# A change to a kernel

A Trainium2 kernel in raw Bass. Each change is traced through the code before it is run; then its result is given, and at the end why.

## The inputs

From the reference program:

~~~python
D_MODEL = 1024
BATCH = 1
SEQ = 256
DEPTH = 1
MEM_LEN = 256
MOBA_HEADS = D_MODEL // 128
MOBA_HEAD_DIM = 64
MOBA_WIDTH = MOBA_HEADS * MOBA_HEAD_DIM
MOBA_BLOCK = 256
MOBA_TOPK = 3
MOBA_Q_CHUNK = 32
GLA_HEADS = 4
GLA_VAL_DIM = (D_MODEL // 2) // GLA_HEADS
GLA_KEY_DIM = GLA_VAL_DIM // 2
GLA_K_WIDTH = GLA_HEADS * GLA_KEY_DIM
GLA_V_WIDTH = GLA_HEADS * GLA_VAL_DIM
GLA_GATE_RANK = 16
GLA_GATE_TEMP = 16.0
GLA_CHUNK = 64
MIX_WIDTH = MOBA_WIDTH + GLA_V_WIDTH
IN_SPLITS = (MOBA_WIDTH, MOBA_WIDTH, MOBA_WIDTH, GLA_K_WIDTH, GLA_K_WIDTH, GLA_V_WIDTH, GLA_V_WIDTH, GLA_GATE_RANK)
IN_WIDTH = 3 * MOBA_WIDTH + 2 * GLA_K_WIDTH + 2 * GLA_V_WIDTH + GLA_GATE_RANK
XATTN_HEADS = 4
XATTN_HEAD_DIM = D_MODEL // XATTN_HEADS
D_FF = 4 * D_MODEL
LN_EPS = 1e-5
RMS_EPS = 1e-6
DEEPNORM_ALPHA = (2.0 * DEPTH) ** 0.25
DEEPNORM_BETA = (8.0 * DEPTH) ** -0.25
kernel_name = "hymba_moba_gla_deepnorm_layer"
_drawn_inputs = setup_inputs
def setup_inputs(seed: int = 0) -> dict:
    key = jax.random.key(seed)
    ks = jax.random.split(key, 32)
    f32 = jnp.float32
    def nrm(k, shape, fan_in, gain=1.0):
        return jax.random.normal(k, shape, f32) * (gain * fan_in ** -0.5)
    L = DEPTH
    b = DEEPNORM_BETA
    in_gains = (1.0, 1.0, b, 1.0, 1.0, b, 1.0, 1.0)
    pieces = [nrm(ks[10 + i], (L, D_MODEL, w), D_MODEL, g) for i, (w, g) in enumerate(zip(IN_SPLITS, in_gains))]
    w_in = jnp.concatenate(pieces, axis=-1)
    xkv = jnp.concatenate([nrm(ks[20], (L, D_MODEL, D_MODEL), D_MODEL), nrm(ks[21], (L, D_MODEL, D_MODEL), D_MODEL, b)], axis=-1)
    return {
        "x": jax.random.normal(ks[0], (BATCH, SEQ, D_MODEL), f32),
        "mem": jax.random.normal(ks[1], (BATCH, MEM_LEN, D_MODEL), f32),
        "w_in": w_in,
        "w_gate_up": nrm(ks[2], (L, GLA_GATE_RANK, GLA_K_WIDTH), GLA_GATE_RANK),
        "b_gate": 0.1 * jax.random.normal(ks[3], (L, GLA_K_WIDTH), f32),
        "gla_norm_g": 1.0 + 0.02 * jax.random.normal(ks[4], (L, GLA_VAL_DIM), f32),
        "w_mix_o": nrm(ks[5], (L, MIX_WIDTH, D_MODEL), MIX_WIDTH, b),
        "ln1_g": 1.0 + 0.02 * jax.random.normal(ks[6], (L, D_MODEL), f32),
        "ln1_b": 0.02 * jax.random.normal(ks[7], (L, D_MODEL), f32),
        "w_xq": nrm(ks[8], (L, D_MODEL, D_MODEL), D_MODEL),
        "w_xkv": xkv,
        "w_xo": nrm(ks[9], (L, D_MODEL, D_MODEL), D_MODEL, b),
        "ln2_g": 1.0 + 0.02 * jax.random.normal(ks[22], (L, D_MODEL), f32),
        "ln2_b": 0.02 * jax.random.normal(ks[23], (L, D_MODEL), f32),
        "w_ff1": nrm(ks[24], (L, D_MODEL, D_FF), D_MODEL, b),
        "w_ff2": nrm(ks[25], (L, D_FF, D_MODEL), D_FF, b),
        "ln3_g": 1.0 + 0.02 * jax.random.normal(ks[26], (L, D_MODEL), f32),
        "ln3_b": 0.02 * jax.random.normal(ks[27], (L, D_MODEL), f32),
    }
def setup_inputs(seed=0):
    import zlib
    import numpy as np
    out = dict(_drawn_inputs(seed))
    spreads = {}
    factors = {'w_gate_up': 2.839,
     'b_gate': 7.089,
     'gla_norm_g': 25.296,
     'ln1_g': 2.716,
     'ln1_b': 2.861,
     'ln2_g': 7.664,
     'ln2_b': 7.863,
     'ln3_g': 7.821,
     'ln3_b': 8.73}
    for name, (base, spread) in spreads.items():
        noise = np.random.default_rng([zlib.crc32(name.encode()), seed]).standard_normal(out[name].shape)
        drawn = base * np.exp(spread * noise) if base else spread * noise
        out[name] = __import__('jax').numpy.asarray(drawn.astype(out[name].dtype))
    for name, factor in factors.items():
        out[name] = (out[name] * factor).astype(out[name].dtype)
    return out
~~~

## The kernel

This version passes the check below. Parts that the changes do not touch are left out, as marked.

~~~python
from contextlib import ExitStack
import numpy as np
import concourse.bass as bass
from concourse import mybir
D = 1024
S = 256
P = 128
HA, DA = 8, 64
HG, DK, DV = 4, 64, 128
CHUNK = 64
RANK = 16
HX, DX = 4, 256
F = 4 * D
# ... lines 14 to 32 left out
S_PRODUCTS = {"P1": ("A11", "B11"), "P2": ("A12", "B21"), "P3": ("S4", "B22"), "P4": ("A22", "T4"),
              "P5": ("S1", "T1"), "P6": ("S2", "T2"), "P7": ("S3", "T3")}
P_BANK = {"P1": 0, "P2": 3, "P3": 2, "P4": 1, "P5": 4, "P6": 5, "P7": 6}
UP_BANK = [7, 6]
ORDER = ["P1", "P2", "P7", "P3", "P5", "P6", "P4"]
FIRST_ORDER = ["P1", "P2", "P4", "P5", "P6", "P7", "P3"]
# ... lines 39 to 44 stand in the diff
    return sum(KINDS[v] != "L" for v in range(p + 1))
def shape_constants():
    c = np.zeros((P, N_CONST), np.float32)
    c[:, C_ID:C_ID + P] = np.eye(P)
    q, k = np.arange(P)[:, None], np.arange(S)[None, :]
    c[:, C_DIST:C_DIST + P] = np.where(k[:, :P] <= q, k[:, :P] - q, MASKED)
# ... lines 51 to 56 left out
CHUNKS = [
    ("w_in", "cols", QG), ("w_in", "cols", QA), ("w_in", "cols", KA), ("w_in", "cols", VA),
    ("w_in", "cols", VG), ("w_in", "cols", RG),
    ("w_xkv", "cols", 0), ("w_xkv", "cols", 512), ("w_xkv", "cols", 1024),
    ("w_mix_o", "rows", 0), ("w_mix_o", "rows", 512),
    ("w_xkv", "cols", 1536),
    ("w_xq", "cols", 0), ("w_xq", "cols", 512),
# ... lines 64 to 118 left out
def build(nc, x, lead, memT, w_in, w_glr, w_gate_up, b_gate, gla_norm_g, w_mix_o, ln1_g, ln1_b, w_xq, w_xkv,
# ... lines 120 to 125 left out
    with ctx:
        def sb(name, shape, dt=f32):
            return ctx.enter_context(nc.sbuf_tensor(name, shape, dt))
        def sem(name):
            return ctx.enter_context(nc.semaphore(name))
# ... lines 131 to 137 left out
        X = sb("X", [P, 2, D])
# ... lines 139 to 153 left out
        stats = sb("stats", [P, 3, 2, 2, 6])
        mv = sb("mv", [P, 3, 2, 2])
        vareps = sb("vareps", [P, 3, 2, 1])
        rstd = sb("rstd", [P, 3, 2, 1])
# ... lines 158 to 208 left out
        mem_lo_pieces = [shared("probs", 512 * h, 512 * h + 512) for h in range(HX)] \
            + [shared("probsT", m * D + c * 512, m * D + (c + 1) * 512) for c in range(2) for m in range(2)]
# ... lines 211 to 218 left out
            .rearrange("p b (m t s) -> p b m t s", m=2, t=2)
        flatB = actB[:].rearrange("p r k s -> p (r k s)")
        blocks = [flatB[:, 0:1792], flatB[:, 1792:3584], shared("probsT", 0, 1792)]
        sums_w = probs[:, 0:2048]
        down_hi = [again[:, at["values"]:at["values"] + 3584], w_hi[:, 0].rearrange("p h n -> p (h n)")[:, 0:3584]]
        down_lo = [again[:, at["values"] + 3584:at["values"] + 7168],
# ... lines 225 to 230 stand in the diff
        wglr_thrice = wglr[:].unsqueeze(2).to_broadcast([P, 8, 3, RANK])
        def level_mask(n):
            return const[:, C_MASK + n * P:C_MASK + (n + 1) * P].bitcast(i32)
        bank = [ctx.enter_context(nc.psum_tensor(f"bank{b}", [P, 512], f32)) for b in range(8)]
        bank_full = [sem(f"bank_full{b}") for b in range(8)]
        bank_free = [sem(f"bank_free{b}") for b in range(8)]
# ... lines 237 to 240 left out
        wglr_zeroed, wglr_hi, wglr_lo = map(sem, ("wglr_zeroed", "wglr_hi", "wglr_lo"))
        wgu_hi, wgu_lo, glr_hi = map(sem, ("wgu_hi", "wgu_lo", "glr_hi"))
# ... lines 243 to 245 left out
        wglr_in, wgu_in, const_in, masks_in = map(sem, ("wglr_in", "wgu_in", "const_in", "masks_in"))
        small_in, x_in = sem("small_in"), sem("x_in")
        ln_in = [sem(f"ln_in{n}") for n in range(3)]
        out_done = sem("out_done")
        dve_link, act_link, pool_link = sem("dve_link"), sem("act_link"), sem("pool_link")
        zabs_done, softplus_done, cum_done = map(sem, ("zabs_done", "softplus_done", "cum_done"))
        reset_done, att_zeroed, headsel_done, half_done = map(sem, ("reset_done", "att_zeroed", "headsel_done", "half_done"))
        lev_q_zeroed = sem("lev_q_zeroed")
        bias_done, score_done, exp_done, prob_done = map(sem, ("bias_done", "score_done", "exp_done", "prob_done"))
# ... lines 255 to 258 left out
        expo_done, decay_done, lev_done, qkdiag_done = map(sem, ("expo_done", "decay_done", "lev_done", "qkdiag_done"))
        ssq_done, meansq_done, rms_done, glao_done = map(sem, ("ssq_done", "meansq_done", "rms_done", "glao_done"))
        var_done, rstd_done, ln_done = map(sem, ("var_done", "rstd_done", "ln_done"))
# ... lines 262 to 264 left out
        cneg_done, cexp_done, cprob_done = map(sem, ("cneg_done", "cexp_done", "cprob_done"))
# ... lines 266 to 270 left out
        up_hi, up_lo, up_full, up_free = map(sem, ("up_hi", "up_lo", "up_full", "up_free"))
        down_raw_hi, down_raw_lo = sem("down_raw_hi"), sem("down_raw_lo")
        t3_in = [sem(f"t3_in{r}") for r in range(2)]
        t2_made, t1_t4_made, wsum_hi, wsum_lo = map(sem, ("t2_made", "t1_t4_made", "wsum_hi", "wsum_lo"))
        halves_added, relu_done, hidden_done, asum_made = map(sem, ("halves_added", "relu_done", "hidden_done", "asum_made"))
# ... lines 276 to 279 left out
        pair_used, product_done, p1_copied, corner_done = map(sem, ("pair_used", "product_done", "p1_copied", "corner_done"))
        corner_full, corner_mid = sem("corner_full"), sem("corner_mid")
        s3_s1_made, s2_made = sem("s3_s1_made"), sem("s2_made")
        def wait_full(eng, name):
            b, before = FILL[name]
            eng.wait_ge(bank_full[b], before + 1)
            return bank[b]
# ... lines 287 to 306 left out
        block_order = [n for c in ("qg", "kg", "qa", "ka") for n in block_order if n.startswith(c)]
        early_raw = raw[:, 0:EARLY, :].rearrange("p u n -> p (u n)").rearrange("p (k n) -> p k n", n=EARLY_ROW)
        def early_part(act_part, w_part, k0, k1, a, b):
            if a < S:
                return act_part[:, k0:k1, :]
            return w_part[:, 0].rearrange("p h (k n) -> p (h k) n", n=512)[:, k0:k1, a - S:b - S]
# ... lines 313 to 318 stand in the diff
            def chunk_source(c, half):
                name, kind, at = CHUNKS[c]
                w = weights[name]
                if kind == "cols":
                    return w[half * 512:(half + 1) * 512, at:at + 512].rearrange("(a p) n -> p a n", p=P)
                return w[at + half * 256:at + (half + 1) * 256, :].rearrange("(a p) n -> p a n", p=P)
            def load(u, src, tiles):
                if u >= RAW:
                    wait_lo(sp, u - RAW)
                sp.dma_start(half_view(u).rearrange("p (a n) -> p a n", a=tiles), src).then_inc(raw_in[u % RAW], 16)
            def load_chunk(c):
                for half in range(2):
                    load(unit(c, half), chunk_source(c, half), 4 if CHUNKS[c][1] == "cols" else 2)
            def load_ln(n):
                g, b = ln_rows[n]
                sp.dma_start(lng, g.partition_broadcast(P)).then_inc(ln_in[n], 16)
                sp.dma_start(lnb, b.partition_broadcast(P)).then_inc(ln_in[n], 16)
            for n, (k0, k1) in enumerate(EARLY_LOADS):
                sp.dma_start(early_raw[:, k0:k1, :].rearrange("p k n -> p (k n)"),
                             lead[:, k0 * EARLY_ROW:k1 * EARLY_ROW]).then_inc(early_in[n], 16)
                if n == WGLR_BEHIND:
                    sp.dma_start(wglr[:].rearrange("p a n -> p (a n)"), w_glr).then_inc(wglr_in, 16)
            load_chunk(1)
            load_chunk(2)
            sp.dma_start(const[:, 0:C_MASK], consts[:, 0:C_MASK]).then_inc(const_in, 16)
            for c in range(3, 6):
                load_chunk(c)
            sp.dma_start(const[:, C_MASK:N_CONST], consts[:, C_MASK:N_CONST]).then_inc(masks_in, 16)
            load(MEM_UNIT, memT.rearrange("(a p) s -> p a s", p=P), 8)
            load_chunk(6)
            sp.dma_start(X[:], x.rearrange("(t p) n -> p t n", p=P)).then_inc(x_in, 16)
# ... lines 350 to 353 left out
            sp.wait_ge(bank_full[FILL["pv1"][0]], FILL["pv1"][1] + 1)
# ... lines 355 to 359 left out
            sp.wait_ge(ln_done, 4)
            load_ln(1)
            for n, (kind, at_pair) in enumerate(FF_UNITS):
                u = unit(C_FF1_0, 1) + 1 + n
                if n < RAW:
                    wait_lo(sp, u - RAW)
                else:
                    was, pair = FF_UNITS[n - RAW]
                    if was == "up":
                        sp.wait_ge(up_lo, pair - 1)
                    else:
                        sp.wait_ge(down_raw_lo, pair + 1)
                        if KINDS[pair] == "S":
                            sp.wait_ge(t1_t4_made, s_rank(pair) + 1)
                if kind == "down":
                    src = w_ff2[at_pair]
                else:
                    src = w_ff1[at_pair] if at_pair < PAIRS else w_ff2[PAIRS - 1]
                sp.dma_start(half_view(u), src).then_inc(raw_in[u % RAW], 16)
            sp.wait_ge(up_lo, PAIRS - 2)
            sp.dma_start(ln3_rows[:, 0:D], ln3_g.partition_broadcast(P)).then_inc(ln_in[2], 16)
# ... lines 381 to 389 stand in the diff
            pool.memset(minus_half[:], -0.5).then_inc(half_done, 1)
            pool.wait_ge(pool_link, 1)
            pool.memset(reset[:, :].rearrange("p (c s) -> p c s", s=CHUNK)[:, :, 0:1], 0.0).then_inc(reset_done, 1)
            pool.memset(headsel[:], 0.0).then_inc(pool_link, 1)
            pool.wait_ge(pool_link, 2)
            pool.memset(headsel[0:64, 0:1], 1.0).then_inc(headsel_done, 1)
# ... lines 396 to 400 left out
            for h in range(HA):
                pool.tensor_scalar(probsT[:, h * 384:(h + 1) * 384], const[:, C_DIST:C_DIST + 384],
                                   SLOPES[h] * DA ** 0.5, None, ALU.mult).then_inc(bias_done, 1)
            for name in ("qg0", "qg1", "kg0", "kg1"):
                wait_out(pool, name)
            pool.tensor_tensor(qkdiag[:], qgT, kgT, ALU.mult).then_inc(qkdiag_done, 1)
# ... lines 407 to 412 left out
            for n in range(len(LEVELS) + 1):
# ... lines 414 to 424 left out
                pool.tensor_tensor(part(lev[n % 2], 0), part(kgT, 0), part(expo[n % 2], 0), ALU.mult).then_inc(lev_done, 1)
                if n == len(LEVELS):
                    pool.tensor_tensor(part(lev[n % 2], 1), part(qgT, 1), part(expo[n % 2], 1), ALU.mult)\
                        .then_inc(lev_done, 1)
                else:
                    for r in range(2):
                        own = slice(64 * r, 64 * r + 64)
# ... lines 432 to 434 left out
                        pool.tensor_tensor(lev_q[n % 2][own, :, r, :].rearrange("p a (b w) -> p a b w", w=w), q, e,
                                           ALU.mult).then_inc(lev_done, 1)
            pool.wait_ge(small_in, 32)
            for t in range(2):
                wait_out(pool, f"rg{t}")
                v = sg[:, t, :].rearrange("p (h n) -> p h n", h=HG)
                pool.tensor_tensor(v, v, gnorm[:, :].unsqueeze(1).to_broadcast([P, HG, DV]), ALU.mult)\
                    .then_inc(gate_done, 1)
            def lo_half(u, half):
                cut = slice(half * 1024, (half + 1) * 1024)
                pool.wait_ge(hi_done, hi_count(u))
                pool.tensor_tensor(w_lo[:, 0, 1, cut], half_view(u)[:, cut], w_hi[:, 0, 1, cut].bitcast(f32),
                                   ALU.subtract).then_inc(pool_lo, 1)
# ... lines 448 to 452 left out
            def inverse_root(n, t, before):
                pool.wait_ge(var_done, 2 * n + before + 1)
                pool.tensor_tensor(rstd[:, n, t, :], vareps[:, n, t, :], minus_half[:, 0:1], ALU.pow)\
                    .then_inc(rstd_done, 1)
            inverse_root(0, 0, 0)
            inverse_root(0, 1, 1)
            pool.wait_ge(ln_done, 4)
            for half in range(2):
                lo_half(unit(12, 1), half)
            def add_b22(q):
                r, u = s_rank(q), ff_unit("down", q)
                pool.wait_ge(raw_in[u % RAW], raw_count(u))
                pool.dma_start(half_view(u)[:, 1536:2048], w_ff2[q, :, 512:1024], accum_op=ALU.add)\
# ... lines 466 to 471 left out
            pool.wait_ge(xT_hi, 6)
            sl = (slice(None), slice(4, 8), slice(0, P))
            pool.tensor_tensor(actA_lo[sl], yT_half, actA_hi[sl].bitcast(f32), ALU.subtract)\
                .then_inc(yT_lo, 1)
            inverse_root(1, 1, 1)
            for q in S_PAIRS[1:]:
# ... lines 478 to 483 stand in the diff
                act.wait_ge(raw_in[u % RAW], raw_count(u))
                if chunk is not None and chunk >= 2:
                    before = chunk - 2
                    if before in ROWS_END:
                        act.wait_ge(rows_used, ROWS_END[before])
                    else:
                        wait_full(act, CHUNK_END[before])
                act.copy(dst, half_view(u)).then_inc(hi_done, 1)
            def hi_half(c, half):
                hi(unit(c, half), w_hi[:, c % 2, half, :], c)
            def evacuate(name, dst, scale=None):
                b = wait_full(act, name)
                if scale is None:
                    return act.copy(dst, b[:, :]).then_inc(freed(name), 1)
                return act.mul(dst, b[:, :], scale).then_inc(freed(name), 1)
            def right(name):
                b = wait_full(act, name)
                dst, scale = block_home[name]
                if scale is None:
                    act.copy(dst, b[:, S:2 * S]).then_inc(right_done, 1)
# ... lines 504 to 506 left out
            act.copy(diag[:], minus_half[:])
            for n, k0, k1, a, b in EARLY_CUTS[1:]:
                act.wait_ge(early_in[n], 16)
                act.copy(early_part(actA_hi, w_hi, k0, k1, a, b), early_raw[:, k0:k1, a:b]).then_inc(early_hi, 1)
                if n == WGLR_BEHIND and b == EARLY_ROW:
                    act.wait_ge(wglr_in, 16)
                    act.wait_ge(wglr_zeroed, 1)
                    act.copy(wglr_parts[:, :, 0:3, 0, :], wglr_thrice).then_inc(wglr_hi, 1)
# ... lines 515 to 519 left out
            act.copy(glrT[:], bank[4][0:6 * RANK, 0:S]).then_inc(glr_hi, 1)
# ... lines 521 to 523 left out
            act.copy(wgu_split[:], wgu[:]).then_inc(wgu_hi, 1)
# ... lines 525 to 548 left out
            def transposed(h):
                b = wait_full(act, f"pt{h}")
                act.copy(probsT[:, h * 384:(h + 1) * 384], b[:, 0:384]).then_inc(freed(f"pt{h}"), 1)
# ... lines 552 to 578 left out
            act.copy(diag[:], b[:, 0:8]).then_inc(freed("diag"), 1)
            hi_half(6, 1)
            exp_r(1)
            def mix(n, name):
# ... lines 583 to 587 left out
                act.copy(dst, b[:, :].rearrange("p (m s) -> p m s", m=dst.shape[1])).then_inc(mix_hi, 1)
            mix(0, "pv0")
            mix(1, "pv1")
            def seed(bank_at, t, c):
                act.mul(bank_at[:, :], X[:, t, c * 512:(c + 1) * 512], ALPHA).then_inc(seeded, 1)
# ... lines 593 to 643 left out
            def piece(k, name=None):
# ... lines 645 to 651 left out
                act.copy(mem_hi_pieces[k], src).then_inc(mem_hi, 1)
# ... lines 653 to 667 left out
            def cq_right(h, m):
                b = wait_full(act, f"xq{h}{m}")
                act.copy(cprobs[:, h, m, :], b[:, S:2 * S]).then_inc(cright_done, 1)
            def cq(h):
                for m in range(2):
                    wait_out(act, f"xq{h}{m}")
                act.copy(cq_hi[:, 2 * h:2 * h + 2, :], cprobs[:, h]).then_inc(cq_hi_done, 1)
# ... lines 675 to 682 left out
            def cT(h):
                b = wait_full(act, f"cpt{h}")
                act.copy(cprobsT_hi[:, h, :, :].rearrange("p m s -> p (m s)"), b[:, :]).then_inc(cT_hi_done, 1)
            def cross(h):
                b = wait_full(act, f"cpv{h}")
                act.copy(actB_hi[:, 2 * h:2 * h + 2, :], b[:, :].rearrange("p (m s) -> p m s", m=2)).then_inc(cross_hi, 1)
# ... lines 689 to 704 left out
            def seed_cross(t):
                act.wait_ge(ln_done, 2 * t + 2)
# ... lines 707 to 725 left out
            def up_high(p):
# ... lines 727 to 732 left out
                act.copy(w_hi[:, 1, p % 2, :], half_view(u)).then_inc(up_hi, 1)
            def down_high(q):
# ... lines 735 to 742 left out
                act.copy(down_hi[q % 2][:, 0:2048], half_view(u)).then_inc(down_raw_hi, 1)
            def first_down_raw():
# ... lines 745 to 747 left out
                act.copy(down_hi[0][:, 0:1536], half_view(u)[:, 0:1536]).then_inc(first_down_hi, 1)
            def first_down_t3():
                act.wait_ge(t3_in[0], 16)
                act.copy(down_hi[0][:, 1536:2048], half_view(ff_unit("down", 0))[:, 1536:2048]).then_inc(down_raw_hi, 1)
            def wsum_high(q):
# ... lines 753 to 760 left out
                act.copy(down_hi[q % 2][:, 2048:3584], sums_w[:, 0:1536]).then_inc(wsum_hi, 1)
            def empty(p, m):
# ... lines 763 to 766 left out
                act.copy(emptied_by[p % 2][:, m], bank[UP_BANK[n] if n < 2 else 7][:, :]).then_inc(up_free, 1)
# ... lines 768 to 774 left out
            def hidden_high(p):
# ... lines 776 to 782 left out
                act.copy(blocks[p % 3][:, 0:width], hidden[p % 2][:, first:first + width]).then_inc(a_hi, 1)
            def first_pieces_high():
                wait_out(act, "ht1")
                act.copy(blocks[0][:, 0:384], hidden[0][:, 128:512]).then_inc(first_a_hi, 1)
            def first_sums_high():
                act.wait_ge(asum_made, 1)
                act.copy(blocks[0][:, 384:896], hidden[0][:, 512:1024]).then_inc(a_hi, 1)
            def first_relu(t):
                wait_full(act, f"hid{t}")
                act.activation(emptied[:, t], bank[FILL[f"hid{t}"][0]][:, :], ACT.Relu).then_inc(freed(f"hid{t}"), 1)
            def seed_product(name, src, scale=ALPHA):
                act.mul(bank[P_BANK[name]][:, :], src, scale).then_inc(seeded, 1)
            def first_hidden(t):
# ... lines 796 to 799 left out
                act.copy(hidden_parts[:, :, :, t, :], b[:, :].rearrange("p (b m s) -> p b m s", b=2, m=2))\
# ... lines 801 to 813 left out
            act.wait_ge(ln_done, 8)
            seed_product("P4", X[:, 0, 512:1024], -ALPHA)
# ... lines 816 to 820 left out
            seed_product("P2", X[:, 1, 512:1024])
# ... lines 822 to 825 left out
            seed_product("P5", X[:, 0, 0:512])
# ... lines 827 to 842 left out
            up_high(PAIRS)
            square(LAST_S + 1)
            hidden_high(LAST_S + 1)
            act.wait_ge(wsum_lo, len(S_PAIRS))
            act.wait_ge(product_done, 1)
            act.copy(first_product, bank[P_BANK["P1"]][:, :]).then_inc(p1_copied, 1)
# ... lines 849 to 854 stand in the diff
            def link(ins):
                chain[0] += 1
                ins.then_inc(dve_link, 1)
                dve.wait_ge(dve_link, chain[0])
            def lo(u, dst, hi_part):
                dve.wait_ge(hi_done, hi_count(u))
                dve.tensor_tensor(dst, half_view(u), hi_part.bitcast(f32), ALU.subtract).then_inc(lo_done, 1)
# ... lines 862 to 866 left out
            for n, (load, k0, k1, a, b) in enumerate(EARLY_CUTS):
# ... lines 868 to 871 left out
                dve.tensor_tensor(early_part(actA_lo, w_lo, k0, k1, a, b), early_raw[:, k0:k1, a:b],
                                  early_part(actA_hi, w_hi, k0, k1, a, b).bitcast(f32), ALU.subtract).then_inc(early_lo, 1)
                if load == WGLR_BEHIND and b == EARLY_ROW:
                    dve.wait_ge(wglr_hi, 1)
                    dve.tensor_tensor(wglr_parts[:, :, 0:3, 1, :], wglr_thrice, wglr_parts[:, :, 0:3, 0, :].bitcast(f32),
                                      ALU.subtract).then_inc(wglr_lo, 1)
            def left(name):
# ... lines 879 to 881 left out
                if scale is None:
                    dve.tensor_tensor(dst, b[:, 0:S], dst, ALU.add).then_inc(freed(name), 1)
                else:
                    dve.scalar_tensor_tensor(dst, b[:, 0:S], scale, dst, ALU.mult, ALU.add).then_inc(freed(name), 1)
            low_rows = slice(2 * RANK, 4 * RANK)
            b = wait_full(dve, "glr")
            dve.wait_ge(glr_hi, 1)
            dve.tensor_tensor(glrT[low_rows, :], b[low_rows, 0:S], glrT[low_rows, :].bitcast(f32), ALU.subtract)\
# ... lines 890 to 893 left out
            low_rows = slice(4 * RANK, 6 * RANK)
            dve.wait_ge(wgu_hi, 1)
            dve.tensor_tensor(wgu_split[low_rows, :], wgu[low_rows, :], wgu_split[low_rows, :].bitcast(f32), ALU.subtract)\
# ... lines 897 to 903 left out
            for f in range(2):
                i = dve.tensor_scalar(zlin[:, f * S:(f + 1) * S], b[:, f * S:(f + 1) * S], bgate[:, f:f + 1], None, ALU.add)
                i.then_inc(freed("z") if f == 1 else dve_link, 1)
            chain[0] += 1
            dve.wait_ge(dve_link, chain[0])
            wait_out(dve, "z")
            dve.scalar_tensor_tensor(zabs, zlin, -1.0, zlin, ALU.mult, ALU.max).then_inc(zabs_done, 1)
            lo_half(2, 1)
            dve.wait_ge(softplus_done, 1)
            link(dve.scalar_tensor_tensor(zlin, zlin, 0.0, zabs, ALU.min, ALU.subtract))
            dve.wait_ge(reset_done, 1)
            dve.tensor_tensor_scan(cum, reset[:], zlin, 0.0, ALU.mult, ALU.add).then_inc(cum_done, 1)
# ... lines 916 to 921 left out
            def score(h):
                b = wait_full(dve, f"score{h}")
                dve.wait_ge(bias_done, h + 1)
                for t, (a, e) in enumerate(((0, P), (P, 3 * P))):
                    i = dve.tensor_tensor_reduce(
                        out=probs[:, h * 384 + a:h * 384 + e], in0=b[:, a:e],
                        in1=probsT[:, h * 384 + a:h * 384 + e], scale=-DA ** -0.5, scalar=3e38,
                        op0=ALU.add, op1=ALU.min, accum_out=negmax[:, 2 * h + t:2 * h + t + 1])
                    i.then_inc(score_done if t == 0 else freed(f"score{h}"), 1)
            def norm(h):
                dve.wait_ge(exp_done, 2 * h + 2)
                link(dve.reciprocal(rsums[:, 2 * h:2 * h + 2], sums[:, 2 * h:2 * h + 2]))
                for t, (a, e) in enumerate(((0, P), (P, 3 * P))):
                    v = probs[:, h * 384 + a:h * 384 + e]
                    dve.tensor_scalar(v, v, rsums[:, 2 * h + t:2 * h + t + 1], None, ALU.mult).then_inc(prob_done, 1)
# ... lines 937 to 950 left out
            def exponents(n):
# ... lines 952 to 956 left out
                if n < len(LEVELS) and LEVELS[n] < CHUNK:
# ... lines 958 to 961 left out
                    link(dve.tensor_tensor(ev[:, :, 0, :], mid, cv[:, :, 0, :], ALU.subtract))
                    dve.tensor_tensor(ev[:, :, 1, :], cv[:, :, 1, :], mid, ALU.subtract).then_inc(expo_done, 1)
# ... lines 964 to 973 left out
                else:
# ... lines 975 to 978 left out
                    dve.tensor_tensor(ev[:, :, 3, :], cv[:, :, 3, :], last(2), ALU.add).then_inc(expo_done, 1)
# ... lines 980 to 992 left out
            def silu(t):
# ... lines 994 to 998 left out
                dve.tensor_tensor(v, v, b[:, :], ALU.mult).then_inc(freed(f"rg{t}"), 1)
            def mix(n, name):
# ... lines 1001 to 1005 left out
                dve.tensor_tensor(actA_lo[sl], b[:, :].rearrange("p (m s) -> p m s", m=hi_part.shape[1]),
                                  hi_part.bitcast(f32), ALU.subtract).then_inc(freed(name), 1)
# ... lines 1008 to 1051 left out
            for t in range(2):
                b = bank[FILL[f"av{t}"][0]]
                for h in range(HG):
# ... lines 1055 to 1057 left out
                    i.then_inc(dve_link if h < HG - 1 else freed(f"av{t}"), 1)
                chain[0] += HG - 1
            for t in range(2):
                dve.wait_ge(ssq_done, 4 * t + 4)
                dve.wait_ge(dve_link, chain[0])
                dve.tensor_scalar(meansq[:, 4 * t:4 * t + 4], ssq[:, 4 * t:4 * t + 4], 1.0 / DV, RMS_EPS,
                                  ALU.mult, ALU.add).then_inc(meansq_done, 1)
            for t in range(2):
                dve.wait_ge(rms_done, t + 1)
                dve.wait_ge(gate_done, t + 1)
                for h in range(HG):
                    v = vg[:, t, h * DV:(h + 1) * DV]
                    dve.scalar_tensor_tensor(v, v, rms[:, 4 * t + h:4 * t + h + 1], sg[:, t, h * DV:(h + 1) * DV],
                                             ALU.mult, ALU.mult).then_inc(glao_done, 1)
# ... lines 1072 to 1077 left out
            def half_stats(n, t, c, banks):
                b, full, _ = banks[c]
                dve.wait_ge(full[0], full[1])
                dve.bn_stats(stats[:, n, t, c, :], b[:, :]).then_inc(dve_link, 1)
                chain[0] += 1
            def normalize(n, t, banks):
                dve.wait_ge(dve_link, chain[0])
                link(dve.bn_aggr(mv[:, n, t, :], stats[:, n, t, :, :].rearrange("p c k -> p (c k)")))
                dve.tensor_scalar(vareps[:, n, t, :], mv[:, n, t, 1:2], LN_EPS, None, ALU.add).then_inc(var_done, 1)
                dve.wait_ge(ln_in[n], 32)
                cols = [slice(c * 512, (c + 1) * 512) for c in range(2)]
                kept = [X[:, t, c] if n == 0 else b[:, :] for c, (b, _, _) in zip(cols, banks)]
                for v, c, (b, _, free) in zip(kept, cols, banks):
                    dve.scalar_tensor_tensor(v, b[:, :], mv[:, n, t, 0:1], lng[:, c],
                                             ALU.subtract, ALU.mult).then_inc(free, 1)
                dve.wait_ge(rstd_done, 2 * n + t + 1)
                for v, c, (_, full, free) in zip(kept, cols, banks):
                    dve.wait_ge(free, full[1])
                    dve.scalar_tensor_tensor(X[:, t, c], v, rstd[:, n, t, :], lnb[:, c],
                                             ALU.mult, ALU.add).then_inc(ln_done, 1)
# ... lines 1098 to 1105 left out
            def xpose(n, name):
# ... lines 1107 to 1110 left out
                dve.tensor_tensor(actA_lo[sl], b[:, :].rearrange("p (m s) -> p m s", m=4),
                                  actA_hi[sl].bitcast(f32), ALU.subtract).then_inc(freed(name), 1)
# ... lines 1113 to 1125 left out
            def cq_left(h, m):
# ... lines 1127 to 1129 left out
                dve.tensor_tensor(v, b[:, 0:S], v, ALU.add).then_inc(freed(f"xq{h}{m}"), 1)
# ... lines 1131 to 1135 left out
            def cT(h):
                b = wait_full(dve, f"cpt{h}")
                dve.wait_ge(cT_hi_done, h + 1)
                dve.tensor_tensor(cprobsT_lo[:, h], b[:, :].rearrange("p (m s) -> p m s", m=2),
                                  cprobsT_hi[:, h].bitcast(f32), ALU.subtract).then_inc(freed(f"cpt{h}"), 1)
# ... lines 1141 to 1149 left out
            def cnorm(h):
# ... lines 1151 to 1153 left out
                for t in range(2):
                    v = cprobs[:, h, t, :]
                    dve.tensor_scalar(v, v, crec[:, 2 * h + t:2 * h + t + 1], None, ALU.mult).then_inc(cprob_done, 1)
# ... lines 1157 to 1199 left out
            def up_low(p):
                dve.wait_ge(up_hi, p - 1)
                dve.tensor_tensor(w_lo[:, 1, p % 2, :], half_view(ff_unit("up", p)),
                                  w_hi[:, 1, p % 2, :].bitcast(f32), ALU.subtract).then_inc(up_lo, 1)
            def down_low(q):
                dve.wait_ge(down_raw_hi, q + 1)
                dve.tensor_tensor(down_lo[q % 2][:, 0:2048], half_view(ff_unit("down", q)),
                                  down_hi[q % 2][:, 0:2048].bitcast(f32), ALU.subtract).then_inc(down_raw_lo, 1)
            def t2_sum(q):
# ... lines 1209 to 1214 left out
                dve.tensor_tensor(sums_w[:, 0:512], w[:, 1536:2048], w[:, 0:512], ALU.subtract).then_inc(t2_made, 1)
            def t1_t4_sums(q):
                r, w = s_rank(q), half_view(ff_unit("down", q))
                dve.wait_ge(t2_made, r + 1)
                dve.tensor_tensor(sums_w[:, 512:1536].rearrange("p (b n) -> p b n", b=2),
                                  sums_w[:, 0:512].unsqueeze(1).to_broadcast([P, 2, 512]),
                                  w[:, 512:1536].rearrange("p (b n) -> p b n", b=2), ALU.subtract).then_inc(t1_t4_made, 1)
            def hidden_piece(q, n):
                return hidden[q % 2][:, n * P:(n + 1) * P]
            def s3_s1_sums(q):
# ... lines 1225 to 1230 left out
                dve.tensor_tensor(v[:, 512:768].rearrange("p (m s) -> p m s", m=2),
                                  hidden_piece(q, 0).unsqueeze(1).to_broadcast([P, 2, P]),
                                  v[:, 128:384].rearrange("p (m s) -> p m s", m=2), ALU.subtract).then_inc(s3_s1_made, 1)
            def s2_sum(q):
                dve.wait_ge(s3_s1_made, q + 1)
                dve.tensor_tensor(hidden_piece(q, 6), hidden_piece(q, 1), hidden_piece(q, 5), ALU.subtract).then_inc(s2_made, 1)
            def s4_sum(q):
                dve.wait_ge(s2_made, q + 1)
                dve.tensor_tensor(hidden_piece(q, 7), hidden_piece(q, 3), hidden_piece(q, 6), ALU.subtract).then_inc(asum_made, 1)
            def wsum_low(q):
# ... lines 1241 to 1244 left out
                dve.tensor_tensor(down_lo[q % 2][:, 2048:3584], sums_w[:, 0:1536],
                                  down_hi[q % 2][:, 2048:3584].bitcast(f32), ALU.subtract).then_inc(wsum_lo, 1)
            def add_halves(p):
                dve.wait_ge(up_free, 2 * (p - 2) + 2)
                v = emptied_by[p % 2]
                dve.tensor_tensor(v[:, :, 0:S], v[:, :, 0:S], v[:, :, S:2 * S], ALU.add)\
                    .then_inc(halves_added, 1)
            def hidden_low(p):
                first, width = 512 - N_RAW_A[KINDS[p]] * P, N_A[KINDS[p]] * P
                dve.wait_ge(a_hi, p + 1)
                dve.tensor_tensor(blocks[p % 3][:, 896:896 + width], hidden[p % 2][:, first:first + width],
                                  blocks[p % 3][:, 0:width].bitcast(f32), ALU.subtract).then_inc(a_lo, 1)
            def first_down_low(a, b):
# ... lines 1258 to 1261 left out
                i = dve.tensor_tensor(down_lo[0][:, a:b], half_view(ff_unit("down", 0))[:, a:b],
                                      down_hi[0][:, a:b].bitcast(f32), ALU.subtract)
# ... lines 1264 to 1269 left out
            def first_pieces_low():
                dve.wait_ge(first_a_hi, 1)
                dve.tensor_tensor(blocks[0][:, 896:1280], hidden[0][:, 128:512], blocks[0][:, 0:384].bitcast(f32),
                                  ALU.subtract).then_inc(first_a_lo, 1)
            def first_sums_low():
                dve.wait_ge(a_hi, 1)
                dve.tensor_tensor(blocks[0][:, 1280:1792], hidden[0][:, 512:1024], blocks[0][:, 384:896].bitcast(f32),
                                  ALU.subtract).then_inc(a_lo, 1)
            def first_square(t):
                wait_out(dve, f"hid{t}")
                v = emptied[:, t]
                dve.tensor_tensor(v, v, v, ALU.mult).then_inc(sq_done, 1)
# ... lines 1282 to 1295 left out
            dve.tensor_tensor(rows_difference, X[:, 1, 0:512], X[:, 0, 0:512], ALU.subtract).then_inc(difference_made, 1)
# ... lines 1297 to 1323 left out
            def last_weights_low(c):
# ... lines 1325 to 1327 left out
                dve.tensor_tensor(lo_part, raw_part, hi_part.bitcast(f32), ALU.subtract).then_inc(last_lo, 1)
# ... lines 1329 to 1331 left out
            def product(name):
                dve.wait_ge(product_done, LAST_ORDER.index(name) + 1)
                return bank[P_BANK[name]][:, :]
            b = product("P2")
            dve.wait_ge(p1_copied, 1)
            dve.tensor_tensor(b, b, first_product, ALU.add).then_inc(corner_done, 1)
            add_halves(LAST_S + 2)
            link(dve.tensor_tensor(first_and_sixth, product("P6"), first_product, ALU.add))
            link(dve.tensor_tensor(with_fifth, product("P5"), first_and_sixth, ALU.add))
            b = product("P3")
            dve.tensor_tensor(b, b, with_fifth, ALU.add).then_inc(corner_done, 1)
            hidden_low(LAST_S + 2)
            last_weights_low(0)
            link(dve.tensor_tensor(with_seventh, product("P7"), first_and_sixth, ALU.add))
            dve.tensor_tensor(bank[P_BANK["P7"]][:, :], product("P5"), with_seventh, ALU.add).then_inc(corner_done, 1)
            b = product("P4")
            dve.tensor_tensor(b, with_seventh, b, ALU.subtract).then_inc(corner_done, 1)
            def last_norm(t, names, before):
                order = {"P2": 1, "P3": 2, "P7": 3, "P4": 4}
                banks = [bank[P_BANK[name]] for name in names]
                for c in sorted(range(2), key=lambda c: order[names[c]]):
                    dve.wait_ge(corner_full, order[names[c]])
                    dve.bn_stats(stats[:, 2, t, c, :], banks[c][:, :]).then_inc(dve_link, 1)
                    chain[0] += 1
                dve.wait_ge(dve_link, chain[0])
# ... lines 1357 to 1370 stand in the diff
        def _(pe):
            def begin(name):
                b, before = FILL[name]
                if before:
                    pe.wait_ge(bank_free[b], before)
                return bank[b]
# ... lines 1377 to 1398 left out
            def rows(c, part, src, names, base, seeds, between={}):
                for t in range(2):
                    for n in range(2):
                        b = bank[FILL[names[2 * t + n]][0]]
# ... lines 1403 to 1416 left out
            for n in WARM_UP:
                pe.matmul(bank[7][:, 0:n], ones[:, 0:P], ones[:, 0:n], start=True, stop=True)
# ... lines 1419 to 1427 left out
            banks = [begin(name) for name in first_names]
# ... lines 1429 to 1438 left out
            for m in range(4):
                if m % 2 == 0:
                    pe.wait_ge(early_hi, early_count(1, EARLY_ROW if m else S + 256) - 1)
                pe.matmul(banks[m][:, 0:S], weight(0, 0, m * P, (m + 1) * P)[0], actA_hi[:, 0, :],
                          start=True, stop=False, skip_group_check=True)
            pe.wait_ge(early_lo, early_count(1, S))
            for m in range(4):
                pe.matmul(banks[m][:, S:2 * S], weight(0, 0, m * P, (m + 1) * P)[0], actA_lo[:, 0, :],
                          start=False, stop=False, skip_group_check=True)
            for k in range(8):
                if k >= 6:
                    low_rank(4 * k - 24)
                if k > 0:
                    pe.wait_ge(early_lo, early_count(k + 1 if k < 6 else 8, S))
                    pe.wait_ge(early_hi, early_count(k + 1, EARLY_ROW) - 1)
                    for m in range(4):
                        high(0, banks[m], k, m)
                pe.wait_ge(early_lo, early_count(k + 1, EARLY_ROW))
                for m in range(4):
                    i = low(0, banks[m], k, m)
# ... lines 1459 to 1461 left out
            banks = []
            def queries(half):
                wait_hi(unit(1, half))
                for k in range(4 * half, 4 * half + 4):
                    for m in range(4):
                        if k == 0:
                            banks.append(begin(qa[m]))
                        high(1, banks[m], k, m)
                wait_lo(pe, unit(1, half))
                for k in range(4 * half, 4 * half + 4):
                    for m in range(4):
                        i = low(1, banks[m], k, m)
# ... lines 1474 to 1556 left out
            def off():
                pe.wait_ge(lev_done, 3 * len(LEVELS) + 2)
                banks = [begin("off0"), begin("off1")]
# ... lines 1560 to 1617 left out
            def transpose_x(n, t, name, halves=(0, 1)):
                for c in halves:
                    b = begin(f"{name}{t}{c}")
                    pe.wait_ge(ln_done, 4 * n + 2 * t + c + 1)
# ... lines 1622 to 1757 left out
            def corner(n, q):
# ... lines 1759 to 1775 left out
                if q == PAIRS - 1:
                    i.then_inc(corner_full, 1)
# ... lines 1778 to 1808 left out
~~~

## The check

Each version is built for the chip and then run in the instruction-level simulator with its race detector on. The run must end, and the outputs must be finite and agree with the reference within bounds. A version can fail by a data race, a semaphore race, a deadlock, NaN or inf, wrong values, a read of memory that it has not written, or a refusal by the build. The simulator fills memory that was never written with NaN and refuses most reads of bytes that still belong to an earlier tile.

## Change 1, to the kernel above

~~~diff
--- before.py
+++ after.py
@@ -39,6 +39,7 @@
 SEED_ORDER = ["P4", "P2", "P5", "P3"]
 LAST_ORDER = ["P1", "P2", "P6", "P5", "P3", "P7", "P4"]
 LAST_S = S_PAIRS[-1]
+SLICE = 192
 def s_rank(q):
     return S_PAIRS.index(q)
 def asum_count(p):
@@ -225,6 +226,7 @@
                    w_lo[:, 0].rearrange("p h n -> p (h n)")[:, 0:3584]]
         first_product, first_and_sixth, with_fifth, with_seventh = [sums_w[:, n * 512:(n + 1) * 512] for n in range(4)]
         rows_difference = with_seventh
+        last_slice = first_product[:, 512 - SLICE:512]
         lev_q = [v[:, :].rearrange("p (a r s) -> p a r s", a=4, r=2) for v in (reset, qkdiag)]
         wglr_split = shared("probs", 0, 1024).rearrange("p (k n) -> p k n", k=8)
         wglr_parts = wglr_split.rearrange("p k (r h n) -> p k r h n", r=4, h=2)
@@ -313,6 +315,7 @@
         def half_view(u):
             return raw[:, u % RAW, :]
         ln3_rows = half_view(ff_unit("up", PAIRS - 1))
+        slice_copied, slice_mid, slice_normed = map(sem, ("slice_copied", "slice_mid", "slice_normed"))
         block = ctx.enter_context(nc.Block())
         @block.sync
         def _(sp):
@@ -381,9 +384,9 @@
             sp.dma_start(ln3_rows[:, D:2 * D], ln3_b.partition_broadcast(P)).then_inc(ln_in[2], 16)
             for n, (t, c) in enumerate([(1, 0), (1, 1), (0, 0), (0, 1)]):
                 sp.wait_ge(ln_done, 8 + n + 1)
-                cols = slice(c * 512, (c + 1) * 512)
+                cols = slice(c * 512, (c + 1) * 512 - (SLICE if (t, c) == (0, 1) else 0))
                 sp.dma_start(out[t * P:(t + 1) * P, cols], X[:, t, cols]).then_inc(out_done, 16)
-            sp.wait_ge(out_done, 64)
+            sp.wait_ge(out_done, 80)
         @block.gpsimd
         def _(pool):
             pool.memset(reset[:], 1.0).then_inc(pool_link, 1)
@@ -478,6 +481,16 @@
                 add_b22(q)
             inverse_root(2, 1, 0)
             inverse_root(2, 0, 1)
+            pool.wait_ge(slice_copied, 1)
+            pool.wait_ge(ln_in[2], 32)
+            pool.wait_ge(rstd_done, 6)
+            pool.tensor_scalar(last_slice, last_slice, mv[:, 2, 0, 0:1], rstd[:, 2, 0, :], ALU.subtract, ALU.mult)\
+                .then_inc(slice_mid, 1)
+            pool.wait_ge(slice_mid, 1)
+            pool.tensor_tensor(last_slice, last_slice, ln3_rows[:, D - SLICE:D], ALU.mult).then_inc(slice_mid, 1)
+            pool.wait_ge(slice_mid, 2)
+            pool.tensor_tensor(X[:, 0, D - SLICE:D], last_slice, ln3_rows[:, 2 * D - SLICE:2 * D], ALU.add)\
+                .then_inc(slice_normed, 1)
         @block.scalar
         def _(act):
             def hi(u, dst, chunk=None):
@@ -849,6 +862,10 @@
             empty(LAST_S + 2, 1)
             square(LAST_S + 2)
             hidden_high(LAST_S + 2)
+            act.wait_ge(corner_full, 4)
+            act.copy(last_slice, bank[P_BANK["P4"]][:, 512 - SLICE:512]).then_inc(slice_copied, 1)
+            act.wait_ge(slice_normed, 1)
+            act.dma_start(out[0:P, D - SLICE:D], X[:, 0, D - SLICE:D]).then_inc(out_done, 16)
         @block.vector
         def _(dve):
             chain = [0]
@@ -1357,14 +1374,16 @@
                 link(dve.bn_aggr(mv[:, 2, t, :], stats[:, 2, t, :, :].rearrange("p c k -> p (c k)")))
                 dve.tensor_scalar(vareps[:, 2, t, :], mv[:, 2, t, 1:2], LN_EPS, None, ALU.add).then_inc(var_done, 1)
                 dve.wait_ge(ln_in[2], 32)
+                ends = [512, 1024 - SLICE if t == 0 else 1024]
                 for c in range(2):
-                    dve.scalar_tensor_tensor(banks[c][:, :], banks[c][:, :], mv[:, 2, t, 0:1], ln3_rows[:, c * 512:(c + 1) * 512],
+                    v = banks[c][:, 0:ends[c] - c * 512]
+                    dve.scalar_tensor_tensor(v, v, mv[:, 2, t, 0:1], ln3_rows[:, c * 512:ends[c]],
                                              ALU.subtract, ALU.mult).then_inc(corner_mid, 1)
                 dve.wait_ge(rstd_done, 4 + before + 1)
                 for c in range(2):
                     dve.wait_ge(corner_mid, 2 * before + c + 1)
-                    dve.scalar_tensor_tensor(X[:, t, c * 512:(c + 1) * 512], banks[c][:, :], rstd[:, 2, t, :],
-                                             ln3_rows[:, D + c * 512:D + (c + 1) * 512], ALU.mult, ALU.add).then_inc(ln_done, 1)
+                    dve.scalar_tensor_tensor(X[:, t, c * 512:ends[c]], banks[c][:, 0:ends[c] - c * 512], rstd[:, 2, t, :],
+                                             ln3_rows[:, D + c * 512:D + ends[c]], ALU.mult, ALU.add).then_inc(ln_done, 1)
             last_norm(1, ["P3", "P2"], 0)
             last_norm(0, ["P7", "P4"], 1)
         @block.tensor
~~~

### Trace

1. The hunks in order.
 - `SLICE = 192` is a new constant.
 - `last_slice = first_product[:, 320:512]` is a view on `probs` columns 320 to 511.
 - Three new semaphores appear: `slice_copied`, `slice_mid`, `slice_normed`.
 - On SP, the fourth output DMA (t=0, c=1) shrinks to columns 512:832, and the final wait becomes 80.
 - Pool gains three instructions on `last_slice`, `mv`, `rstd`, `ln3_rows`, `X`.
 - ACT gains a copy out of the bank of P4 (bank 1), columns 320:512, and an output DMA.
 - DVE's `last_norm` narrows its last half for t=0 to 320 columns.

2. Column arithmetic. For t=0, `ends = [512, 832]`. At c=0, `v` is `banks[0][:, 0:512]` with gains 0:512. At c=1, `v` is `banks[1][:, 0:320]` with gains 512:832. The second pass writes `X[:, 0, 512:832]` with bias `D+512:D+832`. For t=1, `ends = [512, 1024]`, as before. The slice covers `X` 832:1024, gains `D-192:D` = 832:1024, bias `2D-192:2D` = 1856:2048. The bank columns 320:512 of the c=1 half are output columns 832:1024. For t=0 the names are `["P7", "P4"]`, so c=1 is P4. The pieces join without gap or overlap.

3. Formula. Pool makes `(x - mean) * rstd`, then times gain, then plus bias. DVE makes `(x - mean) * gain`, then `* rstd + bias`. These are the same up to rounding. The Pool operands are all SBUF, so the rule that GpSimd cannot reach PSUM is kept. Both pointer scalars come from `mv` and `rstd`; `sb` defaults to f32, so they share a dtype.

4. Do `mv[:, 2, 0]` and `rstd[:, 2, 0]` exist at Pool's first read? `pool.wait_ge(rstd_done, 6)` counts two increments for each n, six in all. The last is from `inverse_root(2, 0, 1)`, which waits `var_done` >= 6. DVE makes that increment after `link(dve.bn_aggr(...))`. `mv` is therefore complete, and the wait on Pool's own semaphore covers `rstd`.

5. Do the Pool instructions order each other? `slice_mid` goes 1, 2 with waits at 1 and 2, and both increments are Pool's own in a chain. The in-place rewrite of `last_slice` is ordered. Gains and biases are covered by `pool.wait_ge(ln_in[2], 32)`, the full total of the two 16-count DMAs.

6. Is `first_product` dead when ACT overwrites its tail? Its readers are the P2 sum and `first_and_sixth`. The second is linked on DVE, and DVE later increments `corner_done` for the fourth time in the P4 combination. PE's `corner` raises `corner_full` once per corner, four in all; its entry waits are in the left-out lines 1759 to 1775. The original DVE code already reads the P4 bank behind `corner_full` 4, and a correct fourth corner has to accumulate after that combination. `with_seventh` lies in columns 1536:2048 of `sums_w`, outside the slice. No overlap of bytes remains.

7. `X[:, 0, 832:1024]` written by Pool: earlier readers include ACT `seed_product("P4", ...)`, whose queue runs before the slice copy, with the seed feeding the bank being finished. Pool waits on `slice_copied`, which comes after. SP now reads only 512:832 for this half, and the ACT DMA waits on `slice_normed`. DVE writes only up to 832. Closed by `act.wait_ge(slice_normed, 1)`.

8. Output completion. SP issues four DMAs of 16, ACT issues one: 64 + 16 = 80. The wait asks for the full sum, so no partial mixture can satisfy it. `ln_done` still gets two increments per `last_norm`, 9 to 12, as SP expects. The total number of semaphores depends on left-out lines, so it cannot be checked against the limit here.

9. Deadlock? ACT's added wait comes after `hidden_high(LAST_S + 2)`, the last printed ACT job. PE needs nothing from ACT afterwards. Pool's waits need ACT's copy and DVE's `var_done`; DVE does not wait on any slice semaphore. The graph has no cycle.

10. Which engines touch bank 1 after `corner_full` reaches 4? ACT: `act.wait_ge(corner_full, 4)` then `act.copy(last_slice, bank[P_BANK["P4"]][:, 320:512])`. DVE, in `last_norm(0)`: `dve.wait_ge(corner_full, order[names[c]])`, which is 4 for P4, then `dve.bn_stats(..., banks[c][:, :])` over all 512 columns of the same bank. Both begin from the same event. Is there any wait between them? DVE's next waits are `dve_link` (its own), `ln_in[2]` (DMA), `rstd_done` (Pool, from `inverse_root`, placed before `pool.wait_ge(slice_copied, 1)`), and `corner_mid` (its own). None depends on `slice_copied`. In the other direction, ACT waits on nothing from DVE after the fourth corner.

11. DVE then writes bank 1: `scalar_tensor_tensor(v, v, ...)` with `v = banks[1][:, 0:320]`. The columns differ from ACT's 320:512, but they lie in one 2 KiB bank on the same 128 partitions. The Trainium skill, on the PSUM page, states that ScalarE and VectorE on one bank and quadrant collide whether the columns are shared or disjoint, reads against reads included, and asks for guarding by bank. Here a read against a read and a read against a write are both left unordered. The narrowing of `v` separates bytes, not banks.

12. Could timing hide it? DVE may still be in `last_norm(1)` on banks 2 and 3 when the fourth corner ends, so ACT's short copy may finish first. That is luck of schedule, not an order; a detector that goes by semaphores sees no edge. In the printed `cT`, where ACT and DVE share a bank, DVE first waits on ACT's copy: `dve.wait_ge(cT_hi_done, h + 1)`. No such wait exists here.

13. Weighing. Arithmetic, SBUF ordering, counters and engine legality all close. What remains is the unordered ACT and DVE use of bank 1, in steps 10 and 11. The values would likely be right in the simulator if only bytes were compared, so the doubt is whether its detector works by bank. The forecast is a PSUM bank conflict between ACT's slice copy and DVE's `bn_stats` or in-place write in `last_norm(0)`.

Verdict before the run: it fails with a data race (chance of passing: 36 in 100).

### Result

The version failed with a data race.

~~~text
PsumBankConflict: PSUM bank conflict (core 0): Activation READ(bank1) and the earlier DVE READ(bank1) both use PSUM bank 1, partitions 0-31, and nothing orders them: the earlier instruction is DVE instruction #439 and engine Activation is only synchronized with DVE instructions through #429.
Prior Instruction I-2083 : DVE BNStats wait:S[corner_full]>=4 out=[dt.float32@stats_set+54:[[72, 128], [1, 6]]] in=[dt.float32@bank1_set:[[512, 128], [1, 512]]]  update:S[dve_link]++1
Current Instruction I-1160 : ACT TensorCopy wait:S[corner_full]>=4 out=[dt.float32@probs_set+320:[[3072, 128], [1, 192]]] in=[dt.float32@bank1_set+320:[[512, 128], [1, 192]]]  update:S[slice_copied]++1
~~~

## Trying a fix

Steps 10 and 11 found it: I-1160 and DVE instruction #439 (I-2083, `bn_stats`) both read bank 1 behind `corner_full` 4, while ACT is synchronized only through #429. DVE must wait on `slice_copied` before that read, which also orders its later in-place write.

~~~diff
--- before.py
+++ after.py
@@ -1369,4 +1369,6 @@
                 for c in sorted(range(2), key=lambda c: order[names[c]]):
                     dve.wait_ge(corner_full, order[names[c]])
+                    if names[c] == "P4":
+                        dve.wait_ge(slice_copied, 1)
                     dve.bn_stats(stats[:, 2, t, c, :], banks[c][:, :]).then_inc(dve_link, 1)
                     chain[0] += 1
~~~

Every DVE use of bank 1 after the fourth corner now follows ACT's copy, and PE's writes precede it through `corner_full` 4. ACT's copy needs nothing from `last_norm(0)`, so no cycle arises, and no count changes. Pool's slice work keeps its own chain. What remains is a hidden fault on bytes of `probs` or `X`, or in `out_done` shared by two issuing engines; its wait takes the full 80, so that is unlikely. Chance of passing: 88 in 100.

The patched version passed the check.

The patched version passes, so the new wait closes no cycle; it was not run on a chip. The patch cures the fault: `slice_copied` orders ACT's copy before DVE's P4 statistics and later write of bank 1. It gives up nothing but the illegal overlap there, and keeps the slice on Pool. "DVE must wait on `slice_copied` before that read" is too strong: the copy could instead follow `bn_stats`, with only DVE's write waiting on it.

## Why change 1 failed

The Trainium skill's PSUM page gives the rule: ScalarE and VectorE together on one bank and quadrant raise `PSUM_COLLISION`, reads against reads and disjoint columns included, and readers mostly get wrong data. Before the change, the printed lines give bank 1 to DVE alone after the fourth corner. On a chip this error and wrong data are therefore to be expected whenever the two accesses overlap in time (not run).

The trace in hindsight. Step 10 decided it, by finding no wait between the two engines in either direction; step 11 added the bank rule. Recounted, the slice columns, the 80 on `out_done`, the six on `rstd_done` and `ln_done` 9 to 12 hold. The result settles step 13's doubt: the message names the conflict by bank and by partitions 0-31, and it reports read against read. Step 6 rested partly on left-out lines 1759 to 1775, and step 8 left the semaphore total open; the patched version adds no semaphore and passes. The message does not name the second pair of step 11, ACT's read against DVE's in-place write. The same wait orders it in the patched version, since the write follows the statistics in DVE's chain.

To carry over. When a change hands part of a PSUM bank to a second engine, check that semaphores order that engine's accesses, directly or through another engine, against every access of the first to the same bank and the same 32-partition quadrant, reads and disjoint columns included. Two waits for the same PE increment give no order between the engines that wait.
